# Order of the TensorE work inside the expert down tile for chunk 5: the transpose of the last hidden chunk and the gathers for the next expert pair

A Trainium2 kernel in raw Bass, reviewed for correctness before it was run.

## The reference

~~~python
import math
import jax, jax.numpy as jnp
from jax import lax
import numpy as np
D_MODEL = 1024
BATCH = 1
SEQ = 256
DEPTH = 2
CTX_LEN = 256
GRID_W = 64
W_FOURIER = D_MODEL // 2
N_FOURIER_GROUPS = 4
W_SSM = D_MODEL // 2
SSM_GROUP = 16
N_SSM_GROUPS = W_SSM // SSM_GROUP
SSM_STATE = 64
DT_MIN = 1e-3
DT_MAX = 1e-1
D_FF = ((8 * D_MODEL // 3 + 255) // 256) * 256
N_EXPERTS = 8
TOP_K = 2
D_FF_EXPERT = 7 * D_MODEL // 2
N_DENSE = (DEPTH + 1) // 2
N_MOE = DEPTH // 2
OFF_SSM = W_FOURIER
OFF_GA = W_FOURIER + W_SSM
OFF_GB = OFF_GA + D_MODEL
IN_COLS = OFF_GB + D_MODEL
EPS = 1e-6
POS_BASE = 10000.0
kernel_name = 'fourier_s5_gated_moe_diffusion_block'
def rmsnorm(x, g):
    xf = x.astype(jnp.float32)
    y = xf * lax.rsqrt(jnp.mean(xf * xf, axis=-1, keepdims=True) + EPS)
    return (y * g.astype(jnp.float32)).astype(x.dtype)
def sincos_2d(rows, dim, dtype):
    t = jnp.arange(rows * GRID_W)
    r = (t // GRID_W).astype(jnp.float32)
    col = (t % GRID_W).astype(jnp.float32)
    quarter = dim // 4
    omega = 1.0 / (POS_BASE ** (jnp.arange(quarter, dtype=jnp.float32) / quarter))
    ar = r[:, None] * omega
    ac = col[:, None] * omega
    return jnp.concatenate([jnp.sin(ar), jnp.cos(ar), jnp.sin(ac), jnp.cos(ac)], axis=-1).astype(dtype)
def adaln(cond, w_mod, b_mod):
    return jnp.split(jax.nn.silu(cond) @ w_mod + b_mod, 6, axis=-1)
def fourier_mix(u):
    b, n, _ = u.shape
    ug = u.reshape(b, n, N_FOURIER_GROUPS, W_FOURIER // N_FOURIER_GROUPS).astype(jnp.float32)
    y = jnp.fft.fft2(ug, axes=(1, 3), norm='ortho').real
    return y.reshape(b, n, W_FOURIER).astype(u.dtype)
def zoh_discretise(a_re, a_im, log_dt, b_re, b_im):
    lam = lax.complex(a_re.astype(jnp.float32), a_im.astype(jnp.float32))
    dt = jnp.exp(log_dt.astype(jnp.float32))[:, None]
    lam_dt = lam * dt
    lam_bar = jnp.exp(lam_dt)
    b_mat = lax.complex(b_re.astype(jnp.float32), b_im.astype(jnp.float32))
    b_bar = ((lam_bar - 1.0) / lam)[..., None] * b_mat
    return lam_dt, lam_bar, b_bar
def _scan_op(e1, e2):
    a1, b1 = e1
    a2, b2 = e2
    return a1 * a2, a2 * b1 + b2
def diag_scan(bu, lam_bar, lam_dt, h0):
    n = bu.shape[1]
    a = jnp.broadcast_to(lam_bar, bu.shape)
    _, h = lax.associative_scan(_scan_op, (a, bu), axis=1)
    if h0 is not None:
        steps = jnp.arange(1, n + 1, dtype=jnp.float32)[:, None, None]
        h = h + jnp.exp(lam_dt[None] * steps)[None] * h0[:, None]
    return h
def s5_branch(u_ctx, u_lat, a_re, a_im, log_dt, b_re, b_im, c_re, c_im, d_skip, need_ctx):
    dtype = u_lat.dtype
    def groups(u):
        return u.reshape(u.shape[0], u.shape[1], N_SSM_GROUPS, SSM_GROUP).astype(jnp.float32)
    uc = groups(u_ctx)
    ul = groups(u_lat)
    d = d_skip.astype(jnp.float32).reshape(N_SSM_GROUPS, SSM_GROUP)
    y_lat = d * ul
    y_ctx = d * uc
    for direction in range(2):
        rev = direction == 1
        flip = (lambda t: jnp.flip(t, axis=1)) if rev else (lambda t: t)
        lam_dt, lam_bar, b_bar = zoh_discretise(a_re[direction], a_im[direction], log_dt[direction],
                                                b_re[direction], b_im[direction])
        c_mat = lax.complex(c_re[direction].astype(jnp.float32), c_im[direction].astype(jnp.float32))
        bu_c = jnp.einsum('blgh,gph->blgp', flip(uc).astype(jnp.complex64), b_bar)
        h_c = diag_scan(bu_c, lam_bar, lam_dt, None)
        bu_l = jnp.einsum('blgh,gph->blgp', flip(ul).astype(jnp.complex64), b_bar)
        h_l = diag_scan(bu_l, lam_bar, lam_dt, h_c[:, -1])
        y_lat = y_lat + flip(jnp.einsum('blgp,ghp->blgh', h_l, c_mat).real)
        if need_ctx:
            y_ctx = y_ctx + flip(jnp.einsum('blgp,ghp->blgh', h_c, c_mat).real)
    def finish(y):
        return jax.nn.gelu(y).reshape(y.shape[0], y.shape[1], W_SSM).astype(dtype)
    return (finish(y_ctx) if need_ctx else None), finish(y_lat)
def merge_branches(p, y_s, w_four, w_glu_a, w_glu_b, w_out):
    g_a = jax.nn.sigmoid(p[..., OFF_GA:OFF_GB])
    g_b = jax.nn.sigmoid(p[..., OFF_GB:])
    y_a = fourier_mix(p[..., :OFF_SSM]) @ w_four
    y_b = (y_s @ w_glu_a) * jax.nn.sigmoid(y_s @ w_glu_b)
    return (g_a * y_a + g_b * y_b) @ w_out
def token_mixer(a_ctx, a_lat, w_in, w_four, a_re, a_im, log_dt, b_re, b_im, c_re, c_im,
                d_skip, w_glu_a, w_glu_b, w_out, need_ctx):
    p_lat = a_lat @ w_in
    if need_ctx:
        p_ctx = a_ctx @ w_in
        s_ctx = p_ctx[..., OFF_SSM:OFF_GA]
    else:
        p_ctx = None
        s_ctx = a_ctx @ w_in[:, OFF_SSM:OFF_GA]
    y_ctx, y_lat = s5_branch(s_ctx, p_lat[..., OFF_SSM:OFF_GA], a_re, a_im, log_dt,
                             b_re, b_im, c_re, c_im, d_skip, need_ctx)
    out_lat = merge_branches(p_lat, y_lat, w_four, w_glu_a, w_glu_b, w_out)
    out_ctx = merge_branches(p_ctx, y_ctx, w_four, w_glu_a, w_glu_b, w_out) if need_ctx else None
    return out_ctx, out_lat
def swiglu(t, w_gate, w_up, w_down):
    return (jax.nn.silu(t @ w_gate) * (t @ w_up)) @ w_down
def moe_swiglu(t, w_router, b_router, w_gate, w_up, w_down):
    b, n, d = t.shape
    tok = t.reshape(b * n, d)
    logits = (tok @ w_router).astype(jnp.float32) + b_router.astype(jnp.float32)
    top_v, top_i = lax.top_k(logits, TOP_K)
    top_w = jax.nn.softmax(top_v, axis=-1)
    combine = jnp.sum(jax.nn.one_hot(top_i, N_EXPERTS, dtype=jnp.float32) * top_w[..., None], axis=1)
    combine = combine.astype(tok.dtype)
    out = jnp.zeros_like(tok)
    for e in range(N_EXPERTS):
        out = out + combine[:, e:e + 1] * swiglu(tok, w_gate[e], w_up[e], w_down[e])
    return out.reshape(b, n, d)
def channel_mixer(l, t, ffn_w_gate, ffn_w_up, ffn_w_down,
                  moe_w_router, moe_b_router, moe_w_gate, moe_w_up, moe_w_down):
    i = l // 2
    if l % 2 == 0:
        return swiglu(t, ffn_w_gate[i], ffn_w_up[i], ffn_w_down[i])
    return moe_swiglu(t, moe_w_router[i], moe_b_router[i], moe_w_gate[i], moe_w_up[i], moe_w_down[i])
def setup_inputs(seed: int = 0) -> dict:
    key = jax.random.key(seed)
    ks = jax.random.split(key, 32)
    f32 = jnp.float32
    def nrm(k, shape, scale):
        return scale * jax.random.normal(k, shape, f32)
    G, P, H = N_SSM_GROUPS, SSM_STATE, SSM_GROUP
    a_im_init = math.pi * jnp.arange(P, dtype=f32)
    return {
        'x': nrm(ks[0], (BATCH, SEQ, D_MODEL), 1.0),
        'c': nrm(ks[1], (BATCH, D_MODEL), 1.0),
        'ctx': nrm(ks[2], (BATCH, CTX_LEN, D_MODEL), 1.0),
        'c_ctx': nrm(ks[3], (D_MODEL,), 1.0),
        'w_mod': nrm(ks[4], (DEPTH, D_MODEL, 6 * D_MODEL), 0.5 * D_MODEL ** -0.5),
        'b_mod': nrm(ks[5], (DEPTH, 6 * D_MODEL), 0.02),
        'norm1_g': 1.0 + nrm(ks[6], (DEPTH, D_MODEL), 0.02),
        'norm2_g': 1.0 + nrm(ks[7], (DEPTH, D_MODEL), 0.02),
        'w_in': nrm(ks[8], (DEPTH, D_MODEL, IN_COLS), D_MODEL ** -0.5),
        'w_four': nrm(ks[9], (DEPTH, W_FOURIER, D_MODEL), W_FOURIER ** -0.5),
        'ssm_a_re': -0.5 + nrm(ks[10], (DEPTH, 2, G, P), 0.01),
        'ssm_a_im': a_im_init + nrm(ks[11], (DEPTH, 2, G, P), 0.01),
        'ssm_log_dt': jax.random.uniform(ks[12], (DEPTH, 2, G), f32, math.log(DT_MIN), math.log(DT_MAX)),
        'ssm_b_re': nrm(ks[13], (DEPTH, 2, G, P, H), (2 * H) ** -0.5),
        'ssm_b_im': nrm(ks[14], (DEPTH, 2, G, P, H), (2 * H) ** -0.5),
        'ssm_c_re': nrm(ks[15], (DEPTH, 2, G, H, P), (2 * P) ** -0.5),
        'ssm_c_im': nrm(ks[16], (DEPTH, 2, G, H, P), (2 * P) ** -0.5),
        'ssm_d': nrm(ks[17], (DEPTH, W_SSM), 1.0),
        'w_glu_a': nrm(ks[18], (DEPTH, W_SSM, D_MODEL), W_SSM ** -0.5),
        'w_glu_b': nrm(ks[19], (DEPTH, W_SSM, D_MODEL), W_SSM ** -0.5),
        'w_out': nrm(ks[20], (DEPTH, D_MODEL, D_MODEL), D_MODEL ** -0.5),
        'ffn_w_gate': nrm(ks[21], (N_DENSE, D_MODEL, D_FF), D_MODEL ** -0.5),
        'ffn_w_up': nrm(ks[22], (N_DENSE, D_MODEL, D_FF), D_MODEL ** -0.5),
        'ffn_w_down': nrm(ks[23], (N_DENSE, D_FF, D_MODEL), D_FF ** -0.5),
        'moe_w_router': nrm(ks[24], (N_MOE, D_MODEL, N_EXPERTS), D_MODEL ** -0.5),
        'moe_b_router': nrm(ks[25], (N_MOE, N_EXPERTS), 0.01),
        'moe_w_gate': nrm(ks[26], (N_MOE, N_EXPERTS, D_MODEL, D_FF_EXPERT), D_MODEL ** -0.5),
        'moe_w_up': nrm(ks[27], (N_MOE, N_EXPERTS, D_MODEL, D_FF_EXPERT), D_MODEL ** -0.5),
        'moe_w_down': nrm(ks[28], (N_MOE, N_EXPERTS, D_FF_EXPERT, D_MODEL), D_FF_EXPERT ** -0.5),
        'final_g': 1.0 + nrm(ks[29], (D_MODEL,), 0.02),
    }
def reference(x, c, ctx, c_ctx, w_mod, b_mod, norm1_g, norm2_g, w_in, w_four,
              ssm_a_re, ssm_a_im, ssm_log_dt, ssm_b_re, ssm_b_im, ssm_c_re, ssm_c_im, ssm_d,
              w_glu_a, w_glu_b, w_out, ffn_w_gate, ffn_w_up, ffn_w_down,
              moe_w_router, moe_b_router, moe_w_gate, moe_w_up, moe_w_down, final_g):
    rows = x.shape[1] // GRID_W
    h = x + sincos_2d(rows, D_MODEL, x.dtype)[None]
    z = ctx
    for l in range(DEPTH):
        need_ctx = l < DEPTH - 1
        sh1, sc1, g1, sh2, sc2, g2 = [m[:, None, :] for m in adaln(c, w_mod[l], b_mod[l])]
        csh1, csc1, cg1, csh2, csc2, cg2 = adaln(c_ctx, w_mod[l], b_mod[l])
        a_lat = rmsnorm(h, norm1_g[l]) * (1.0 + sc1) + sh1
        a_ctx = rmsnorm(z, norm1_g[l]) * (1.0 + csc1) + csh1
        o_ctx, o_lat = token_mixer(a_ctx, a_lat, w_in[l], w_four[l],
                                   ssm_a_re[l], ssm_a_im[l], ssm_log_dt[l],
                                   ssm_b_re[l], ssm_b_im[l], ssm_c_re[l], ssm_c_im[l], ssm_d[l],
                                   w_glu_a[l], w_glu_b[l], w_out[l], need_ctx)
        h = h + g1 * o_lat
        f_lat = rmsnorm(h, norm2_g[l]) * (1.0 + sc2) + sh2
        h = h + g2 * channel_mixer(l, f_lat, ffn_w_gate, ffn_w_up, ffn_w_down,
                                   moe_w_router, moe_b_router, moe_w_gate, moe_w_up, moe_w_down)
        if need_ctx:
            z = z + cg1 * o_ctx
            f_ctx = rmsnorm(z, norm2_g[l]) * (1.0 + csc2) + csh2
            z = z + cg2 * channel_mixer(l, f_ctx, ffn_w_gate, ffn_w_up, ffn_w_down,
                                        moe_w_router, moe_b_router, moe_w_gate, moe_w_up, moe_w_down)
    return rmsnorm(h, final_g)
_drawn_inputs = setup_inputs
def setup_inputs(seed=0):
    import zlib
    import numpy as np
    out = dict(_drawn_inputs(seed))
    spreads = {}
    factors = {'ctx': 64.0,
     'c_ctx': 64.0,
     'norm1_g': 8.0,
     'norm2_g': 3.573,
     'ssm_a_re': 64.0,
     'ssm_a_im': 43.576,
     'ssm_log_dt': 46.744,
     'ssm_b_re': 46.864,
     'ssm_b_im': 42.56,
     'ssm_c_re': 59.64,
     'ssm_c_im': 46.112,
     'moe_b_router': 4.614,
     'final_g': 8.531}
    for name, (base, spread) in spreads.items():
        noise = np.random.default_rng([zlib.crc32(name.encode()), seed]).standard_normal(out[name].shape)
        drawn = base * np.exp(spread * noise) if base else spread * noise
        out[name] = __import__('jax').numpy.asarray(drawn.astype(out[name].dtype))
    for name, factor in factors.items():
        out[name] = (out[name] * factor).astype(out[name].dtype)
    return out
~~~

## The kernel before

This version passed the check below.

Parts that the change does not touch are left out, as marked.

~~~python
from contextlib import ExitStack
import numpy as np
import concourse.bass as bass
from concourse import mybir
F32 = mybir.dt.float32
F32R = mybir.dt.float32r
I32 = mybir.dt.int32
U32 = mybir.dt.uint32
ALU = mybir.AluOpType
ACT = mybir.ActivationFunctionType
AX = mybir.AxisListType
P = 128
D = 1024
KD = D // P
CTX = 256
SEQ = 256
NT = CTX + SEQ
DEPTH = 2
WF = 512
MB = WF // P
CHUNK = 8
NCH = NT // CHUNK
ST = 64
SG = 16
FF = 2816
FB = FF // P
PARTS = (12, 10)
NE = 8
FE = 3584
FCH = FE // 512
EPS = 1e-6
RING = 3
MRING = 3
SLOT = 4096
PLACES = KD // 2 * (SEQ // 64 + 64)
NLAG = 2 * CHUNK - 1
GW = NLAG * SG
ADA_TILES = 12 * DEPTH
MOD_BATCH = (4, 8, 12, ADA_TILES)
FFN_MOD = 12
MOD_TILE = (0, 1, 2, 3, 4, 5, 7, 10, 11, 12, 13, 14)
MOD_BEHIND = (1, 2, 3, 4, 5, 6, 7, 10, 12, 13, 14, 15)
PAIR_TILE = (2, 4, 6, 11, 13, 15)
ROWS_TILE = (4, 11, 15)
ITS = 2 * MB
NBP = 5
READ_BUF = ((3, 2, 0, 1, 3, 2, 0, 1), (4, 5, 0, 1, 4, 5, 0, 1))
TURNED = ((0, 1, 2, 4, 6), (3, 5, 7))
HALF_C = NCH // 2
C_ID, C_ONE, C_SEL, C_E16, C_MC = 0, 128, 256, 264, 280
C_FIRST = 282
C_TRI, C_IOTA, C_CS, C_CN, C_SN = 282, 410, 666, 922, 1434
C_N = 1946
# ... lines 54 to 83 left out
def program(nc, a, out, bps, cks, gds, uds, yds):
    top = ExitStack()
    with top:
        def sem(name):
            return top.enter_context(nc.semaphore(name))
        def sb(stack, name, shape, dt=F32):
            return stack.enter_context(nc.sbuf_tensor(name, shape, dt))
        ps = top.enter_context(nc.psum_tensor("ps", [P, 8, 512], F32))
# ... lines 92 to 207 left out
        for part, size in enumerate(PARTS):
            for m in range(part * PARTS[0], part * PARTS[0] + size):
                ffn_keys += [("gate", 0, m), ("up", 0, m)]
            ffn_keys += [("down" + str(part), 0, m) for m in range(8)]
        dense(ffn_keys[:4], (4, 5, 6, 7))
        dense(ffn_keys[4:], (0, 1, 4, 5))
# ... lines 214 to 260 left out
        SLOT_OF = {("w_in", 0, 0): 2, ("mod", 0, 6): 1, ("w_in", 0, 4): 1, ("mod", 0, 7): 0, ("w_in", 0, 5): 0,
# ... lines 262 to 264 left out
        FFN_SLOT = (0, 2, 1)
# ... lines 266 to 271 left out
        moves = stream
        stream = [k for k in stream if k[0] not in ("pack", "toep", "ys")]
        stream_at = {k: i for i, k in enumerate(stream)}
        slot_at, use_at, before_at = [], [], []
        first = stream_at[ffn_tiles[0]]
        for i, key in enumerate(stream):
            if i < first:
                slot = SLOT_OF.get(key, i % RING)
            elif key[0] == "mod":
                slot = FFN_SLOT[2]
            elif key in ffn_tiles[0:15]:
                slot = FFN_SLOT[ffn_tiles.index(key) % 2]
            else:
# ... lines 285 to 291 left out
        for l in range(DEPTH):
# ... lines 293 to 302 left out
            for n in range(4):
                for part in range(2):
                    last_use[("ffn_down" + str(part), l, n)] = ("down" + str(part), l, 2 * n + 1)
        moe_order = [("gate", 0), ("up", 0)]
        for c in range(1, FCH):
            moe_order += [("gate", c), ("up", c), ("down", c - 1)]
        moe_order += [("down", FCH - 1)]
        moe_at = {k: i for i, k in enumerate(moe_order)}
        def tile_src(key):
# ... lines 312 to 353 left out
        G = sb(mix, "G", [P, KD, NT])
# ... lines 355 to 360 left out
        OW = sb(out0_high, "OW", [P, 2, SLOT], F32R)
# ... lines 362 to 378 left out
        GR = sb(mix, "GR", [P, 2 * SLOT])
        G2 = GR[:, 0:SLOT].rearrange("p (k t) -> p k t", k=KD)
        R3 = GR[:, SLOT:2 * SLOT]
        Q = R3.rearrange("p (a m c) -> p a m c", a=4, m=4)
# ... lines 383 to 405 left out
        H = sb(mix, "H", [P, NCH + 1, 2, 32])
# ... lines 407 to 414 left out
        BLOCKS = [("ga", 0, m) for m in range(2, 8)] + [("f", 0, m) for m in range(4)] + [("gb", 0, m) for m in range(8)]
        BLOCK_HIGH = [GA0] + [GAs[i % 4] for i in range(9)] + [GH0, GH1, GH2, GH1, GH4, GH5, GH4, GH5]
        GATES = BLOCKS.index(("gb", 0, 0))
# ... lines 418 to 434 left out
        FOUR_HIGH = [aTh0[:, 4 + m, :] for m in range(4)] + [FHs[m][:] for m in range(4)]
# ... lines 436 to 445 left out
        SQ = sb(squares, "SQ", [P, KD, NT])
# ... lines 447 to 454 left out
        FWH = [sb(ffn, "FWH0", [P, SLOT], F32R), FWH1]
# ... lines 456 to 465 left out
        WH = [sb(moe, f"WH{i}", [P, SLOT], F32R) for i in range(2)]
        WL = [sb(moe, f"WL{i}", [P, SLOT], F32R) for i in range(2)]
# ... lines 468 to 480 left out
        S = sb(moe, "S", [P, 2, 2 * P], F32R)
# ... lines 482 to 527 left out
        MISC = len(misc_order)
        FIRST = 5
        FTOK_BANK = (0, 1, 2, 4)
        TILES = len(moe_order)
        HALF = SLOT // 2
        first_pass = [("before", 0, "G", g) for g in range(4)] + [("before", 0, "W", 0)]
        for i_ in range(NE // 2):
            first_pass += [(i_,) + m_ for m_ in misc_order
                           if (i_, m_[0], m_[1]) != (0, 0, "S") and not ((i_, m_[0]) == (NE // 2 - 1, 1) and m_[1] in "WG")]
        highs0 = [m_ for m_ in first_pass if m_[2] in "TG"]
        highs = [m_ for m_ in misc_order if m_[1] in "TG"]
        def misc_use(pas, i, what, par=0):
            if pas == 0:
                u, x = first_pass.index((i, par) + what), 0
            elif isinstance(i, str):
                u, x = len(first_pass) + [("G", 0), ("G", 1), ("G", 2), ("G", 3), ("W", 0)].index(what), 0
            else:
# ... lines 545 to 552 left out
        def pairs_of(eng, pas, body):
# ... lines 554 to 556 left out
            else:
                with eng.Fori(0, NE // 2) as i:
                    body(i)
        def at_end(pas, i, par):
            return pas == 0 and (i, par) == (NE // 2 - 1, 1)
        @block.sync
        def _(sp):
            sp.dma_start(silu_c[:], a["cT"]).then_inc(cond_in, 16)
            sp.dma_start(con[:, 0:C_FIRST], a["con"][:, 0:C_FIRST]).then_inc(con_in, 16)
            def ring_load(key):
# ... lines 567 to 580 left out
                if key[0] == "ck":
                    for b in range(6):
                        sp.wait_ge(cw_stored[b], reads_stored(key[1], 4 * key[2] + 3, b))
                if before_at[n] is not None:
                    before = stream[before_at[n]]
                    if before[0] == "mod" and before[2] >= FFN_MOD:
                        sp.wait_ge(mod_step, 2 * KD * (before[2] - FFN_MOD + 1))
                    elif before[0] == "mod":
                        sp.wait_ge(mod_rows_done, before[2] + 1)
                    else:
# ... lines 591 to 620 left out
            for key in moves:
                if key[0] == "pack":
                    pack_load(key[1])
                elif key[0] == "toep":
                    toep_load(key[1])
                elif key[0] == "ys":
                    ys_move(key[1], key[2])
                else:
# ... lines 629 to 638 left out
            def expert(e, pas):
                x = e + NE * pas
                for t in range(MRING, TILES + MRING):
# ... lines 642 to 644 left out
                    if t < TILES:
                        load(t, e, x)
                    elif pas == 0:
                        load(t - TILES, e + 1, x + 1)
                    else:
# ... lines 650 to 666 left out
        def _(act):
# ... lines 668 to 705 left out
            def turned(l, n):
                mh, q = n // 4, n % 4
                b = 0 if n in TURNED[0] else 1
                BW = (BWs, BW1)[b]
# ... lines 710 to 1009 left out
            def pair(pas, i):
                for par in range(2):
# ... lines 1012 to 1017 left out
                    for t, (kind, c) in enumerate(moe_order):
                        if (kind, c) == ("down", 6) and at_end(pas, i, par):
                            continue
                        act.wait_ge(tile_done, x * TILES + t + 1)
                        if kind == "gate":
# ... lines 1023 to 1026 left out
                            if c >= 1:
                                take_high(pas, i, ("T", c - 1), hTh[:, (c - 1) % 2].rearrange("p a c -> p (a c)"), par)
                        if (kind, c) == ("up", 5) and not at_end(pas, i, par):
                            take_weights(pas, i, par, 1 - par)
                        if (kind, c) == ("up", 6):
                            if par and not at_end(pas, i, par):
                                for g in range(2):
                                    take_high(pas, i, ("G", g), xg_high(g), par)
# ... lines 1035 to 1037 left out
                            continue
                        if (kind, c, par) == ("down", 5, 1) and not at_end(pas, i, par):
                            for g in range(2, 4):
                                take_high(pas, i, ("G", g), xg_high(g), par)
                        if (kind, c) == ("down", 6) and not pas:
                            for h in range(2):
                                outputs_high(h, par)
                        if t + 2 < TILES or not at_end(pas, i, par):
                            split(t + 2, (par + t) % 2, x)
            begin(0)
# ... lines 1048 to 1066 left out
        def _(dve):
            V = nc.vector
# ... lines 1069 to 1081 left out
            BIG = 12582912.0
# ... lines 1083 to 1277 left out
            def mod_add(i, blocks):
                if i not in MOD_TILE:
                    return
                t = FFN_MOD + MOD_TILE.index(i)
# ... lines 1282 to 1413 left out
            for l in range(DEPTH):
# ... lines 1415 to 1459 left out
                UN = 8
# ... lines 1461 to 1551 left out
                if l == 0:
# ... lines 1553 to 1557 left out
                    for part, size in enumerate(PARTS):
# ... lines 1559 to 1572 left out
                        for m in range(8):
                            residual(("down" + str(part), l, m), l, m, 40, 0, part == 1)
                            if m % 2 == 0:
                                weights_low(tile + 1)
# ... lines 1577 to 1669 left out
            def pair(pas, i):
                for par in range(2):
# ... lines 1672 to 1678 left out
                    for t, (kind, c) in enumerate(moe_order):
                        if kind == "gate" and c >= 1:
                            take_low(pas, i, ("T", c - 1), ht(hTh, c - 1), ht(hTl, c - 1), par)
                        if (kind, c) == ("gate", 0) and not head:
                            for j in range(2):
                                scatter(pas, i, j, par)
                        if kind == "up":
# ... lines 1686 to 1689 left out
                            V.tensor_tensor(hd[:, c % 2, :], gs[:, c % 2, :], ps[:, 2 * (c % 2) + 1, :],
                                            ALU.mult).then_inc(hid_ready, 1)
                        if (kind, c) == ("up", 0) and not head:
                            for j in range(2, 4):
                                scatter(pas, i, j, par)
                        if (kind, c) == ("up", 1) and par and not at_end(pas, i, par):
                            onehot(pas, e + 1)
                            token_weights(e + 1)
                        if (kind, c) == ("up", 6):
                            if par and not at_end(pas, i, par):
                                for g in range(2):
                                    take_low(pas, i, ("G", g), xg(XGh, g), xg(XGl, g), par)
# ... lines 1702 to 1704 left out
                            continue
                        if (kind, c, par) == ("down", 5, 1) and not at_end(pas, i, par):
                            for g in range(2, 4):
                                take_low(pas, i, ("G", g), xg(XGh, g), xg(XGl, g), par)
                        if (kind, c) == ("down", 6) and not pas and not at_end(pas, i, par):
                            for h in range(2):
                                dve.wait_ge(ye_ready, x * 2 + h + 1)
                                outputs_low(h, par)
                        if t + 2 < TILES or not at_end(pas, i, par):
                            split(t + 2, (par + t) % 2, x)
            begin(0)
# ... lines 1716 to 1738 left out
        def _(pe):
# ... lines 1740 to 1810 left out
            def split_product(key, wh, wl, xh, xl, n, m0, tile):
                bank = bank_for(pe, key)
                for k in range(n):
                    if m0 is not None:
                        pe.wait_ge(hid_high, m0 + k + 1)
                    mm(bank, wh[:, k, :], xh(k), start=(k == 0), stop=False)
                for k in range(n):
                    if m0 is not None:
                        pe.wait_ge(hid_low, m0 + k + 1)
                    mm(bank, wh[:, k, :], xl[:, k, :], start=False, stop=False)
# ... lines 1821 to 1985 left out
            def first_hidden():
                wh, wl = (v.rearrange("p (u k c) -> p u k c", u=2, k=KD)
                          for v in (FWH[0][:], ringl[slot_at[stream_at[ffn_tiles[0]]]][:]))
                outs = [(bank_for(pe, (n_u, 0, m)), u, m) for m in range(2) for u, n_u in enumerate(("gate", "up"))]
                for k in range(KD):
                    pe.wait_ge(a_high, k + 1)
                    for bank, u, m in outs:
                        mm(bank, wh[:, u, k, P * m:P * m + P], aTh[:, k, :], start=(k == 0), stop=False)
                pe.wait_ge(w_low, 1)
                for k in range(KD):
                    for bank, u, m in outs:
                        mm(bank, wl[:, u, k, P * m:P * m + P], aTh[:, k, :], start=False, stop=False)
                for k in range(KD):
                    pe.wait_ge(a_ready, KD + k + 1)
                    for bank, u, m in outs:
                        last = mm(bank, wh[:, u, k, P * m:P * m + P], aTl[:, k, :], start=False, stop=(k == KD - 1))
                        if k == KD - 1:
                            last.then_inc(dense_done, 1)
            for l in range(DEPTH):
# ... lines 2005 to 2148 left out
                    if l == 0 and m in (0, 1, 2, 3, 5, 7):
                        turn(1, {0: 2, 1: 3, 2: 4, 3: 5, 5: 6, 7: 7}[m])
                if l == 0:
                    mod_sums(10)
                for name in ("glub", "glua"):
                    w = slot(("w_" + name[:3] + "_" + name[3], l, 0))[:].rearrange("p (k c) -> p k c", k=MB)
                    pe.wait_ge(ys_in, 16 * 2 * (l + 1))
                    for m in range(8):
                        product((name, l, m), [(w[:, k, P * m:P * m + P], pack[:, k, 0:CHUNK * n]) for k in range(MB)], n_)
                        if l == 0 and name == "glub" and m >= 2:
                            lags(1, m - 2)
                        if l == 0 and name == "glua" and m < 2:
                            lags(1, 6 + m)
                        if l == 0 and name == "glub" and m == 0:
                            mod_turn(10)
                    if l == 0 and name == "glub":
                        mod_sums(11)
                if l == 0:
                    mod_turn(11)
                if l:
                    split_outputs()
                if l == 0:
                    split_mixed()
                sums(l, 1)
                if l == 0:
                    idle_bank = bank_for(pe, ("gate", 0, 1))
                else:
                    taken(pe, ("out", 1, 5))
                    idle_bank = ps[:, 5, :]
                keep_on(idle_bank, 3)
                inverse_rows(l, 1)
                keep_on(idle_bank, 2 if l else 4)
                if l == 0:
                    for i_, (name, _, t) in enumerate(ffn_tiles):
                        pe.wait_ge(w_high, i_ + 1)
                        part = int(name[-1]) if name[-1] in "01" else None
                        w_ = tile_src(ffn_tiles[i_]).shape[-1]
                        low = ringl[slot_at[stream_at[ffn_tiles[i_]]]][:, 0:w_]
                        if i_ == 0:
                            first_hidden()
                        elif part is None:
                            wh, wl = (v.rearrange("p (u k c) -> p u k c", u=2, k=KD) for v in (FWH[i_ % 2][:], low))
                            for m in range(2):
                                for u, n_u in enumerate(("gate", "up")):
                                    split_product((n_u, l, 2 * t + m), wh[:, u, :, P * m:P * m + P],
                                                  wl[:, u, :, P * m:P * m + P], lambda k: aTh[:, k, :], aTl, KD, None, i_ + 1)
                                if m == 0 and i_ in PAIR_TILE:
                                    mod_pair(FFN_MOD + 2 * PAIR_TILE.index(i_) + 1)
                        else:
                            wh, wl = (v.rearrange("p (k c) -> p k c", k=PARTS[part])
                                      for v in (FWH[i_ % 2][:, 0:w_], low))
                            for m in range(2):
                                split_product((name[4:], l, 2 * t + m), wh[:, :, P * m:P * m + P],
                                              wl[:, :, P * m:P * m + P], hidh, hidl, PARTS[part],
                                              part * PARTS[0] if t + m == 0 else None, i_ + 1)
                                if m == 0 and i_ in PAIR_TILE:
                                    mod_pair(FFN_MOD + 2 * PAIR_TILE.index(i_) + 1)
                        if i_ - 1 in ROWS_TILE:
                            mod_turn(FFN_MOD + 4 * ROWS_TILE.index(i_ - 1) + 3)
            for k in range(KD):
                pe.wait_ge(a_ready, (2 * DEPTH - 1) * KD + k + 1)
                for t in range(2):
                    last = mm(ps[:, 7 - t, 0:NE], aT[:, k, CTX + P * t:CTX + P * t + P], wrt[:, k, :],
                              start=(k == 0), stop=(k == KD - 1))
                if k == KD - 1:
                    last.then_inc(logits_done, 1)
                for t in range(2):
                    last = nc.tensor.transpose(ps[:, FTOK_BANK[2 * t + k // 4], P * (k % 4):P * (k % 4) + P],
                                               aT[:, k, CTX + P * t:CTX + P * t + P], ident)
                    if k % 4 == 3:
                        last.then_inc(ftok_done, 1)
            keep_on(idle_bank, 5)
            pe.wait_ge(sel_ready, 1)
            tri = con[:, C_TRI:C_TRI + P]
            mm(ps[:, 7, 16:24], tri, sel[:, 0, :], start=True, stop=True)
            mm(ps[:, 7, 24:32], ones, sel[:, 0, :], start=True, stop=False)
            mm(ps[:, 7, 24:32], tri, sel[:, 1, :], start=False, stop=True)
            mm(ps[:, 7, 32:40], ones, sel[:, 0, :], start=True, stop=False)
            mm(ps[:, 7, 32:40], ones, sel[:, 1, :], start=False, stop=True).then_inc(rank_done, 1)
            keep_on(idle_bank, 3)
            pe.wait_ge(ftok_low, 2)
            def misc(pas, i, what, par=0):
                b, n, _ = misc_use(pas, i, what, par)
                if not (pas == 0 and i == "before" and what in (("G", 0), ("G", 1))):
                    pe.wait_ge(misc_taken[b], n)
                return ps[:, 6 + b, :]
            def gather(pas, i, g, par=0):
                bank = misc(pas, i, ("G", g), par)
                for k in range(2):
                    o = P * (2 * g + k)
                    for n, (f, t) in enumerate(((ftokh, 0), (ftokl, 0), (ftokh, 1), (ftokl, 1))):
                        last = mm(bank[:, 2 * P * k:2 * P * k + 2 * P], f[:, t, o:o + P], S[:, t, :],
                                  start=(n == 0), stop=(n == 3))
                last.then_inc(misc_done, 1)
            def turn_weights(pas, i, par, of):
                bank = misc(pas, i, ("W", 0), par)
                for t in range(2):
                    nc.tensor.transpose(bank[:, P * t:P * t + P], S[:, t, P * of:P * of + P].bitcast(F32), ident)
                for t in range(2):
                    last = mm(bank[:, SEQ:SEQ + 1], S[:, t, P * of:P * of + P].bitcast(F32), wtok[:, t, of:of + 1],
                              start=(t == 0), stop=(t == 1))
                last.then_inc(misc_done, 1)
            def turn_hidden(pas, i, x, c, par):
                bank = misc(pas, i, ("T", c), par)
                pe.wait_ge(hid_ready, x * FCH + c + 1)
                for j in range(4):
                    last = nc.tensor.transpose(bank[:, P * j:P * j + P], hd[:, c % 2, P * j:P * j + P], ident)
                last.then_inc(misc_done, 1)
            def scatter(pas, i, j, par, of):
                bank = misc(pas, i, ("S", j), par)
                for i_ in range(2):
                    m = 2 * j + i_
                    for y, part in enumerate((yeh, yel)):
                        last = mm(bank[:, 256 * i_:256 * i_ + 256], part[:, P * m:P * m + P], SelT[:, of, :],
                                  start=(y == 0), stop=(y == 1))
                last.then_inc(misc_done, 1)
            def begin(pas):
                pe.wait_ge(onehot_ready, NE // 2 * pas + 1)
                for g in range(4):
                    if g == 2:
                        pe.wait_ge(ftok_low, 4)
                    gather(pas, "before", g)
                pe.wait_ge(wtok_ready, NE // 2 * pas + 1)
                turn_weights(pas, "before", 0, 0)
            def gathered(pas, i, par):
                for g in range(2, 4):
                    b, n, _ = misc_use(pas, i, ("G", g), par)
                    pe.wait_ge(misc_taken[b], n + 1)
            def last_outputs(outs, wh, wl, high):
                pe.wait_ge(high_done, high + 2)
                for h, (out_, pairs, _, _) in enumerate(outs):
                    for (ah, al), o in pairs:
                        mm(out_, ah, wh[:, o:o + 512], start=False, stop=False)
                        mm(out_, al, wh[:, o:o + 512], start=False, stop=False)
                    pe.wait_ge(low_done, high + 2)
                    for q, ((ah, _), o) in enumerate(pairs):
                        last = mm(out_, ah, wl[:, o:o + 512], start=False, stop=(q == len(pairs) - 1))
                    last.then_inc(first_half if h == 0 else tile_done, 1)
            def pair(pas, i):
                for par in range(2):
                    e = i * 2 + par
                    x = e + NE * pas
                    head = pas == 0 and (i, par) == (0, 0)
                    for t, (kind, c) in enumerate(moe_order):
                        buf = (par + t) % 2
                        high = x * (2 * TILES) + 2 * t
                        if kind == "down":
                            outs = [(ps[:, 4 + h, :],
                                     [((hTh[:, c % 2, j, :], hTl[:, c % 2, j, :]), D * j + 512 * h)
                                      for j in range(4)], c == 0, c == FCH - 1) for h in range(2)]
                            b, n, _ = misc_use(pas, i, ("T", c), par)
                            pe.wait_ge(misc_taken[b], n + 1)
                        else:
                            outs = [(ps[:, 2 * (c % 2) + (kind == "up"), :],
                                     [((XGh[:, k, P * par:P * par + P], XGl[:, k, P * par:P * par + P]), 512 * k)
                                      for k in range(KD)], True, True)]
                            if kind == "gate" and c >= 2:
                                pe.wait_ge(hid_ready, x * FCH + c - 1)
                        if at_end(pas, i, par) and (kind, c) == ("down", 6):
                            last_outputs(outs, WH[buf], WL[buf], high)
                            continue
                        seen = 0
                        for out_, pairs, first, final in outs:
                            for q, ((ah, al), o) in enumerate(pairs):
                                half = 1 if kind == "down" and q < 2 else 2 if kind == "down" else 1 + (q >= 4)
                                if half > seen:
                                    pe.wait_ge(high_done, high + half)
                                    seen = half
                                mm(out_, ah, WH[buf][:, o:o + 512], start=(first and q == 0), stop=False)
                                mm(out_, al, WH[buf][:, o:o + 512], start=False, stop=False)
                            if (kind, c, seen) == ("down", 5, 2) and out_ is outs[0][0]:
                                turn_hidden(pas, i, x, 6, par)
                            elif (kind, c, par) == ("down", 5, 1) and not at_end(pas, i, par):
                                for g in range(2, 4):
                                    gather(pas, i, g, par)
                        seen = 0
                        for out_, pairs, first, final in outs:
                            for q, ((ah, al), o) in enumerate(pairs):
                                half = 1 if kind == "down" and q < 2 else 2 if kind == "down" else 1 + (q >= 4)
                                if half > seen:
                                    pe.wait_ge(low_done, high + half)
                                    seen = half
                                last = mm(out_, ah, WL[buf][:, o:o + 512], start=False,
                                          stop=(final and q == len(pairs) - 1))
                        last.then_inc(tile_done, 1)
                        if kind == "gate":
                            if c == 0:
                                if not head:
                                    pe.wait_ge(ye_low, x * 2)
                                    for j in range(2):
                                        scatter(pas, i, j, par, 1 - par)
                            else:
                                turn_hidden(pas, i, x, c - 1, par)
                        if (kind, c) == ("up", 0) and not head:
                            for j in range(2, 4):
                                scatter(pas, i, j, par, 1 - par)
                        if (kind, c) == ("up", 5) and not at_end(pas, i, par):
                            if par:
                                pe.wait_ge(wtok_ready, i + (NE // 2 * pas + 2))
                            turn_weights(pas, i, par, 1 - par)
                        if (kind, c) == ("up", 6):
                            if par and not at_end(pas, i, par):
                                for g in range(2):
                                    gather(pas, i, g, par)
                if not at_end(pas, i, 1):
                    gathered(pas, i, 1)
            begin(0)
            pe.wait_ge(count_ready, 1)
            most = pe.value_load(cnti[0:1, 0:1], min_val=0, max_val=SEQ)
            gathered(0, "before", 0)
            pairs_of(pe, 0, lambda i: pair(0, i))
            with pe.If(most > P):
                begin(1)
                gathered(1, "before", 0)
                pairs_of(pe, 1, lambda i: pair(1, i))
                pe.wait_ge(ye_low, 4 * NE)
            for j in range(4):
                pe.wait_ge(ye_low, 2 * NE - 1 + j // 2)
                for i_ in range(2):
                    m = 2 * j + i_
                    for y, part in enumerate((yeh, yel)):
                        last = mm(ps[:, j, 256 * i_:256 * i_ + 256], part[:, P * m:P * m + P], SelT[:, 1, :],
                                  start=(y == 0), stop=(y == 1))
                last.then_inc(last_done, 1)
            for k in range(KD):
                pe.wait_ge(last_squared, k + 1)
                for g in range(2):
                    last = mm(ps[32 * g:32 * g + 32, 4, 0:P], ones[:, 0:32], fin[:, k, P * g:P * g + P],
                              start=(k == 0), stop=(k == KD - 1))
            last.then_inc(last_sums, 1)
            pe.wait_ge(last_inverse, 1)
            for g in range(2):
                last = mm(ps[:, 5, P * g:P * g + P], ident[0:ST, 32 * g:32 * g + 1].to_broadcast([ST, P]),
                          rms[0:ST, 0:P], start=True, stop=True)
            last.then_inc(last_spread, 1)
def layout(x, c, ctx, c_ctx, w_mod, b_mod, norm1_g, norm2_g, w_in, w_four, ssm_a_re, ssm_a_im, ssm_log_dt,
           ssm_b_re, ssm_b_im, ssm_c_re, ssm_c_im, ssm_d, w_glu_a, w_glu_b, w_out, ffn_w_gate, ffn_w_up,
           ffn_w_down, moe_w_router, moe_b_router, moe_w_gate, moe_w_up, moe_w_down, final_g):
    def cut(w, rows, cols):
        lead = w.shape[:-2]
        k, n = w.shape[-2:]
        w = w.reshape(*lead, k // P, P, n // cols, cols)
        nl = len(lead)
        w = w.transpose(*range(nl), nl + 2, nl + 1, nl, nl + 3)
        return w.reshape(*lead, n // cols, P, (k // P) * cols)
    def vec(v):
        v = v.reshape(*v.shape[:-1], v.shape[-1] // P, P)
        return np.moveaxis(v, -1, 0)
    r = {"con": constants(), "pos": positions()}
    tok = np.concatenate([ctx[0], x[0]], axis=0)
    r["xT"] = tok.T.reshape(KD, P, NT).transpose(1, 0, 2)
    r["cT"] = np.stack([vec(c_ctx), vec(c[0])], axis=-1)
    r["w_mod"] = cut(w_mod, D, 512).reshape(ADA_TILES, P, SLOT)
    r["bmod"] = vec(b_mod)
    r["gains"] = vec(np.stack([norm1_g[0], norm2_g[0], norm1_g[1], norm2_g[1], final_g]))
    r["w_in"] = cut(w_in, D, 512)
    r["w_out"] = cut(w_out, D, 512)
    for n, w in (("w_four", w_four), ("w_glu_a", w_glu_a), ("w_glu_b", w_glu_b)):
        r[n] = cut(w, WF, D)[:, 0]
    def states(v):
        v = v.reshape(DEPTH, 2, MB, 4, 2, ST, -1).transpose(4, 5, 0, 2, 1, 3, 6)
        return v.reshape(P, DEPTH, 32, -1)
    def both(re, im):
        return np.stack([states(re), states(im)], axis=2)
    r["lam"] = np.stack([states(ssm_a_re), states(ssm_a_im)], axis=1).reshape(P, 2, 2 * 32)
    r["ldt"] = states(np.broadcast_to(ssm_log_dt[..., None], ssm_a_re.shape)).reshape(P, 2 * 32)
    cr, ci = (v.swapaxes(-1, -2) for v in (ssm_c_re, ssm_c_im))
    r["bc"] = np.stack([both(ssm_b_re, ssm_b_im), both(cr, ci)], axis=2)\
        .transpose(1, 0, 2, 3, 4, 5).reshape(DEPTH, P, 2 * 2 * 32 * SG)
    r["dskip"] = vec(ssm_d)
    g = cut(ffn_w_gate[0], D, 256)
    u = cut(ffn_w_up[0], D, 256)
    r["ffn_gu"] = np.concatenate([g, u], axis=-1)
    r["ffn_down0"] = cut(ffn_w_down[0, :PARTS[0] * P], PARTS[0] * P, 256)
    r["ffn_down1"] = cut(ffn_w_down[0, PARTS[0] * P:], PARTS[1] * P, 256)
    r["wrt"] = moe_w_router[0].reshape(KD, P, NE).transpose(1, 0, 2)
    r["brt"] = np.broadcast_to(moe_b_router[0], (P, NE))
    r["moe_gate"] = cut(moe_w_gate[0], D, 512).reshape(NE * FCH, P, SLOT)
    r["moe_up"] = cut(moe_w_up[0], D, 512).reshape(NE * FCH, P, SLOT)
    r["moe_down"] = moe_w_down[0].reshape(NE, FCH, 4, P, D).transpose(0, 1, 3, 2, 4).reshape(NE * FCH, P, SLOT)
    return {k: np.ascontiguousarray(v) for k, v in r.items()}
def declare(nc, arrays):
    a = {k: nc.dram_tensor("in_" + k, v.shape, F32, kind="ExternalInput").ap() for k, v in arrays.items()}
    out = nc.dram_tensor("out", (P, KD, SEQ), F32, kind="ExternalOutput").ap()
    bps = nc.dram_tensor("bps", (2, P, SLOT), F32, kind="Internal").ap()
    cks = nc.dram_tensor("cks", (2 * DEPTH, P, SLOT), F32, kind="Internal").ap()
    gds = nc.dram_tensor("gds", (DEPTH, MB, P, GW), F32, kind="Internal").ap()
    uds = nc.dram_tensor("uds", (DEPTH, MB, P, NT), F32, kind="Internal").ap()
    yds = nc.dram_tensor("yds", (DEPTH, MB, P, NT), F32, kind="Internal").ap()
    program(nc, a, out, bps, cks, gds, uds, yds)
def kernel(**inputs):
    import concourse.bacc as bacc
    from concourse.bass_utils import run_bass_kernel_spmd
    arrays = layout(**{k: np.asarray(v) for k, v in inputs.items()})
    nc = bacc.Bacc("TRN2", target_bir_lowering=False, num_devices=1, dynamic_dma_scratch_size=128)
    declare(nc, arrays)
    r = run_bass_kernel_spmd(nc, [{"in_" + k: v for k, v in arrays.items()}], core_ids=[0])
    y = r.results[0]["out"]
    return np.ascontiguousarray(y.transpose(1, 0, 2).reshape(D, SEQ).T)[None]
~~~

## The change

In the mixture-of-experts loop, TensorE fits the transpose of hidden chunk 6 between the high-part matmuls of the `("down", 5)` tile and, on odd experts, two gathers for the next pair after them, before the low pass. The change issues that transpose halfway through the second output half, after its second weight pair, instead of between the two halves. This gives VectorE four more matmuls' time to finish chunk 6 of `hd` and to free the miscellaneous PSUM bank, so TensorE stalls less. The gathers stay after the second output half.

~~~diff
--- before.py
+++ after.py
@@ -2315,11 +2315,11 @@
                                     pe.wait_ge(high_done, high + half)
                                     seen = half
                                 mm(out_, ah, WH[buf][:, o:o + 512], start=(first and q == 0), stop=False)
                                 mm(out_, al, WH[buf][:, o:o + 512], start=False, stop=False)
-                            if (kind, c, seen) == ("down", 5, 2) and out_ is outs[0][0]:
-                                turn_hidden(pas, i, x, 6, par)
-                            elif (kind, c, par) == ("down", 5, 1) and not at_end(pas, i, par):
+                                if (kind, c, q) == ("down", 5, 1) and out_ is outs[1][0]:
+                                    turn_hidden(pas, i, x, 6, par)
+                            if (kind, c, par) == ("down", 5, 1) and not at_end(pas, i, par) and out_ is outs[1][0]:
                                 for g in range(2, 4):
                                     gather(pas, i, g, par)
                         seen = 0
                         for out_, pairs, first, final in outs:
~~~

## The check

The check is the build for the chip, then a run in the instruction-level simulator with its race detector on. The run must end, and the outputs must be finite and agree with the reference within bounds. The ways it can end:

A. it passes
B. a data race: two accesses to the same memory (SBUF, PSUM or DRAM) that nothing orders, a PSUM bank conflict among them
C. a semaphore race: a wait that different increments can meet, or an increment or clear that is not ordered with a wait and can change what the wait sees
D. deadlock or hang: instructions wait on each other for ever, whether the build finds the cycle, the simulator stops, or the run times out
E. NaN or inf turns up in an output or on the way
F. wrong values: finite, but they differ from the reference by more than the check allows
G. a read of memory that was never written or still holds another tile's data, or an access out of bounds
H. the build refuses the kernel: no space, an operand or instruction that the hardware rules do not allow, or a check of the builder such as low-precision accumulation
I. the chip stops the program with an error

## The review, before the run

The edit touches only the TensorE stream, inside `pair`, for `(kind, c) == ("down", 5)`. The question is which instructions change places and whether any wait or increment lies between the old place and the new one.

**Order before and after.** For a down tile, `outs` has two entries (banks 4 and 5), each with four pairs and two matmuls per pair.
- Before: 8 matmuls into bank 4, `turn_hidden(6)`, 8 into bank 5, then gathers G2 and G3 if `par` is 1 and it is not the end.
- After: 8 into bank 4, 4 into bank 5 (q = 0, 1), `turn_hidden(6)`, 4 into bank 5 (q = 2, 3), then the same gathers.

The only exchange is four bank-5 matmuls with one `turn_hidden`.

**Waits crossed.** In the first output, `half` goes to 1 and then 2, so `seen` is 2 when the second output starts. `if half > seen` is then false for all its q, so the four matmuls carry no wait, and `then_inc` is attached only after the low pass. The sequence on TensorE is unchanged: `high_done` +1, `high_done` +2, `misc_taken`, `hid_ready`, `misc_done`, the gathers' waits and increments, `low_done`, `tile_done`. An unchanged sequence adds no cycle and no new way to meet a wait.

**How often it fires.** q = 1 occurs once per output, and `out_ is outs[1][0]` tests the same object that the loop unpacked. So there is one `turn_hidden(6)` per expert, for both parities, for the end expert and for the second pass. That is four transposes and one `misc_done`, as before. For gate and up tiles `outs` has one entry, but the tuple comparison fails first and `outs[1]` is never evaluated.

**Gathers.** Formerly the `elif` could only be reached on the second output, because the first always took the `if` branch for this tile. The new explicit `out_ is outs[1][0]` keeps exactly that. G2 and G3 are still issued once, after T6, so the order of miscellaneous uses matches what `misc_use` numbers. If G3 returns to T6's bank, its `misc_taken` wait is met by the takes after tile `up 6`, which do not wait for `down 5` to finish. That was already so.

**The matmuls that now come earlier.** They read `hTh[:, 1]`, `hTl[:, 1]` and `WH[buf]`. The T5 `pe.wait_ge(misc_taken[b], n + 1)` at the top of the tile covers the first two. The two `high_done` waits cover both halves of `WH`. They never needed the waits inside `turn_hidden`.

**The transpose that now comes later.** It reads `hd[:, 0]`, guarded by `pe.wait_ge(hid_ready, x * FCH + c + 1)`, which is 7x + 7 for c = 6. It writes bank 6 or 7 after `misc_taken`. Another engine that reuses `hd[:, 0]` or that bank must wait, directly or through a chain of other engines' waits, on `misc_done` or a later TensorE signal. Both still follow the transpose, and no signal was moved ahead of it.

**PSUM accumulation.** This place deserves the least trust, because the transpose now sits inside one output's run of matmuls. The Trainium skill's page "PSUM — Partial Sum Buffer" says a starting write clears the written-bits of its own bank and quadrants only. The transpose goes to bank 6 or 7 and the open sum is in bank 5. That sum is open from c = 0 to c = 6 and already spans T transposes and gathers. At c = 5 `first` is false, so no bits in bank 5 are cleared.

**Numerics.** The order of additions into banks 4 and 5 is the same, and so is the transposed data. Results should be bit-identical.

**Shapes and space.** No operand, buffer or instruction count changes, so nothing new is offered to the builder. The end expert's `last_outputs` path handles only `down 6` and is untouched.

Chances: A 0.95, B 0.01, C 0.01, D 0.01, E 0.002, F 0.008, G 0.002, H 0.006, I 0.002.

Forecast: A

## The result

The version passed the check. It also gave the right result on a Trainium2 chip.

## An earlier try

An earlier version of this change failed with a data race:

~~~text
PsumBankConflict: PSUM bank conflict (core 0): DVE READ(ps) and the earlier PE WRITE(ps) both use PSUM bank 7, partitions 0-31, and nothing orders them: the earlier instruction is PE instruction #5481 and engine DVE is only synchronized with PE instructions through #5453. Two engines may not access one 2048-byte PSUM bank within the same 32-partition quadrant at the same time, reads included and whether or not their bytes overlap (here partitions 0-127 on PE and 0-127 on DVE): the bank is one single-ported RAM per partition and the hardware does not arbitrate. On trn2 the NEFF runs to completion and NRT reports TRAINIUM_NC_ERROR_TYPE_PSUM_COLLISION (NRT_EXEC_COMPLETED_WITH_ERR, code 1004), a colliding read can return corrupted data and a colliding Activation or DVE write is mostly dropped; measured for every pairing of a PE write, an Activation read or write and a DVE read or write in one block, clean across quadrants and across banks. Order the two with a semaphore wait, or put them on different banks. (neuron-cc's scheduler fences such pairs, in a pass concourse does not run; Tile serializes the accesses to each PSUM bank.)
[cut]
~~~

From that version to this one:

~~~diff
--- before.py
+++ after.py
@@ -2312,19 +2312,19 @@
                             for q, ((ah, al), o) in enumerate(pairs):
                                 half = 1 if kind == "down" and q < 2 else 2 if kind == "down" else 1 + (q >= 4)
                                 if half > seen:
                                     pe.wait_ge(high_done, high + half)
                                     seen = half
                                 mm(out_, ah, WH[buf][:, o:o + 512], start=(first and q == 0), stop=False)
                                 mm(out_, al, WH[buf][:, o:o + 512], start=False, stop=False)
                                 if (kind, c, q) == ("down", 5, 1) and out_ is outs[1][0]:
                                     turn_hidden(pas, i, x, 6, par)
-                            if (kind, c, par) == ("down", 5, 1) and not at_end(pas, i, par):
+                            if (kind, c, par) == ("down", 5, 1) and not at_end(pas, i, par) and out_ is outs[1][0]:
                                 for g in range(2, 4):
                                     gather(pas, i, g, par)
                         seen = 0
                         for out_, pairs, first, final in outs:
                             for q, ((ah, al), o) in enumerate(pairs):
                                 half = 1 if kind == "down" and q < 2 else 2 if kind == "down" else 1 + (q >= 4)
                                 if half > seen:
                                     pe.wait_ge(low_done, high + half)
                                     seen = half
~~~

## Why

**The TensorE stream keeps its sequence of waits and increments.** Before the change, `turn_hidden` for chunk 6 came between the two outputs of `("down", 5)`. Now it comes after q = 1 of the second output, so it has swapped places with four matmuls into bank 5. Those four carry no wait. The first output raises `seen` to 2, so `if half > seen:` is false throughout the second. They carry no increment either: `last.then_inc(tile_done, 1)` comes after the low pass. Every signal and every wait on TensorE therefore keeps its place relative to the others.

**The operands of the four matmuls were already guarded.** `hTh` and `hTl` for c = 5 are covered by `pe.wait_ge(misc_taken[b], n + 1)` at the head of the tile. `WH[buf]` is covered by the two `high_done` waits of the first output.

**The transposes run later than before, under the same guards.** The wait `pe.wait_ge(hid_ready, x * FCH + c + 1)` still precedes the read of `hd`, and `misc` still waits for the bank to be taken. The one `misc_done` increment still hangs on the last of the four transposes.

**Bank 5's open sum survives.** The transposes write bank 6 or 7, from `return ps[:, 6 + b, :]`. The Trainium skill, in "PSUM — Partial Sum Buffer", limits a starting write's clearing of written-bits to its own bank and quadrants. The values agreed with the reference in both runs.

**The gathers must be issued once, after the transpose.** Here the earlier try decides. In the version before, the chain `if ... out_ is outs[0][0]: ... elif` kept the gathers off the first output: that output took the `if` branch. Moving `turn_hidden` into the q loop broke the chain. The earlier try tested only `(kind, c, par) == ("down", 5, 1) and not at_end(pas, i, par)`, which holds after each of the two outputs.

Counted out for one odd expert that is not the end, the earlier try issued G2, G3, T6, G2, G3. That is five `misc_done` increments where the stream should give three, with two of them ahead of T6. `misc_done` is one counter that names no use, so an early gather's count can stand for T6. A reader can then go to its bank while TensorE is still to write it or is writing it. The tool reported that kind of fault: a DVE read and a PE write of bank 7, with DVE synchronized with PE only through #5453 while the write was #5481.

Adding `out_ is outs[1][0]` to the gathers was the whole difference between that try and the version that passed. It restores T6, G2, G3 and three increments.

A second small slip would do similar harm. Without `out_ is outs[1][0]` on the new transpose line, q = 1 would match in both outputs and T6 would be issued twice per expert (not run).

**What the evidence does not settle.** The readers' waits on `misc_done`, the end of the body of `misc_use` and the place where T6 is taken are in lines left out. The path from the extra increments to the conflict is therefore inferred, and which use was being read and which TensorE instruction wrote are not known. The runs do not say whether `with pe.If(most > P)` was taken, so the second pass may rest on reading alone. No timing is shown, so whether the later transpose saves any stall is open.

## On a chip

For the tested inputs the same version also gave the right result on a Trainium2 chip. In general a simulator pass rests on its model of ordering, and the Trainium skill's "PSUM — Partial Sum Buffer" says the chip does not arbitrate a bank conflict but ends with an error status and can return wrong data. Inputs that take a different branch at `most > P` are covered by no run shown.

## The review in hindsight

The forecast was right. Two steps decided it. The first was the finding that the exchanged matmuls carry neither wait nor increment, so that "The sequence on TensorE is unchanged". The second was the paragraph on the gathers: "Formerly the `elif` could only be reached on the second output, because the first always took the `if` branch for this tile. The new explicit `out_ is outs[1][0]` keeps exactly that." The earlier try failed for want of exactly that condition.

There are two weak points, neither of which made a conclusion wrong. The review named PSUM accumulation as the place that "deserves the least trust". The earlier try shows that the thin place was the guard on the gathers, and the review did not work out what two extra `misc_done` increments would do.

It also stated as fact that the `misc_taken` wait for T6's bank "is met by the takes after tile `up 6`". The printed code shows takes of T(c - 1) only at gate tiles, which reach T5. The take of T6 is in lines left out, so the claim may be true but cannot be checked from what is printed. The conclusion did not need that claim, since the order of T6, G2 and G3 had not changed.

## What to carry to other kernels

When a branch of an `if`/`elif` chain is moved elsewhere, write down what the chain had excluded and check that the remaining branch still excludes it. In a loop that emits instructions, count how often each emitted group now fires and in which order. Readers that wait on one shared counter cannot tell a duplicate or early increment from the one they expect. For a pure reordering on one engine, list its waits and increments before and after; if that list is the same, go on to check, for each instruction that changed places, its operands and banks, the waits that now come before it and the increments that now come after it.
